# A change to a kernel

A Trainium2 kernel in Tile for eight cores. Each change is traced through the code before it is run; then its result is given, and at the end why.

## The inputs

From the reference program:

~~~python
D_MODEL = 1024
BATCH = 1
SEQ = 1024
DEPTH = 1
N_META = 16
BLOCK = 128
FRONT = BLOCK
BR_WIDTH = D_MODEL // 2
N_BRANCH = 4
HG_HEADS = 4
HG_DK = BR_WIDTH // HG_HEADS
SB_HEADS = 8
SB_DH = BR_WIDTH // SB_HEADS
POOL_WINDOWS = (2, 4, 8, 16)
POOL_GROUP = BR_WIDTH // len(POOL_WINDOWS)
CONV_WIDTH = 3
D_FF = 4 * D_MODEL
N_SPLIT = 11
IN_COLS = N_SPLIT * BR_WIDTH + N_BRANCH * D_MODEL
EPS = 1e-6
kernel_name = "hybrid_hgrn2_pool_stickbreak_shortconv"
F32 = jnp.float32
_drawn_inputs = setup_float32
def setup_float32(seed: int = 0) -> dict:
    key = jax.random.key(0)
    ks = jax.random.split(key, 16)
    def nrm(k, shape, fan_in):
        return jax.random.normal(k, shape, F32) * (fan_in ** -0.5)
    def gain(k, shape, s=0.02):
        return 1.0 + s * jax.random.normal(k, shape, F32)
    return {
        "x": jax.random.normal(ks[0], (BATCH, SEQ, D_MODEL), F32),
        "meta_tokens": jax.random.normal(ks[1], (N_META, D_MODEL), F32),
        "lb_logits": 0.5 * jax.random.normal(ks[2], (DEPTH, BR_WIDTH), F32),
        "norm1_g": gain(ks[3], (DEPTH, D_MODEL)),
        "w_in": nrm(ks[4], (DEPTH, D_MODEL, IN_COLS), D_MODEL),
        "hg_norm_g": gain(ks[5], (DEPTH, BR_WIDTH)),
        "pool_w": nrm(ks[6], (DEPTH, len(POOL_WINDOWS), POOL_GROUP, POOL_GROUP), POOL_GROUP),
        "pool_scale": gain(ks[7], (DEPTH, BR_WIDTH), 0.1),
        "conv_w": nrm(ks[8], (DEPTH, CONV_WIDTH, BR_WIDTH), CONV_WIDTH),
        "w_branch": nrm(ks[9], (DEPTH, N_BRANCH, BR_WIDTH, D_MODEL), BR_WIDTH),
        "w_o": nrm(ks[10], (DEPTH, D_MODEL, D_MODEL), D_MODEL),
        "norm2_g": gain(ks[11], (DEPTH, D_MODEL)),
        "w_up": nrm(ks[12], (DEPTH, D_MODEL, D_FF), D_MODEL),
        "w_down": nrm(ks[13], (DEPTH, D_FF, D_MODEL), D_FF),
        "final_norm_g": gain(ks[14], (D_MODEL,)),
    }
def setup_float32(seed=0):
    import zlib
    import numpy as np
    out = dict(_drawn_inputs(seed))
    spreads = {}
    factors = {'meta_tokens': 2.864,
     'norm1_g': 2.753,
     'hg_norm_g': 64.0,
     'norm2_g': 11.296,
     'final_norm_g': 8.246,
     'pool_scale': 4.47}
    for name, (base, spread) in spreads.items():
        noise = np.random.default_rng([zlib.crc32(name.encode()), seed]).standard_normal(out[name].shape)
        drawn = base * np.exp(spread * noise) if base else spread * noise
        out[name] = __import__('jax').numpy.asarray(drawn.astype(out[name].dtype))
    for name, factor in factors.items():
        out[name] = (out[name] * factor).astype(out[name].dtype)
    return out
def setup_inputs():
    return {k: jnp.asarray(v).astype(jnp.bfloat16) for k, v in setup_float32(0).items()}
~~~

## The kernel

This version passes the check below. Parts that the changes do not touch are left out, as marked.

~~~python
import numpy as np
import ml_dtypes
import concourse.bass as bass
from concourse import mybir
ACT = mybir.ActivationFunctionType
ALU = mybir.AluOpType
BF = mybir.dt.bfloat16
F32 = mybir.dt.float32
GROUPS = [list(range(8))]
EPS = 1e-6
LEVELS = (32, 16, 8, 4, 2, 1)
WINDOWS = (2, 4, 8, 16)
LATER = 400
C_ID = 0
C_M = C_ID + 128
C_BAND = C_M + 448
C_BPREV = C_BAND + 64
C_BMETA = C_BPREV + 64
C_SUF = C_BMETA + 64
C_CHI = C_SUF + 128
C_ONE = C_CHI + 2
C_NEG = C_ONE + 128
C_MASK = C_NEG + 128
C_PAR = C_MASK + 896
C_SEL = C_PAR + 128
C_N = C_SEL + 64
def _tables():
    t = np.zeros((8, 128, C_N), np.float32)
    i = np.arange(128)
    for pid in range(8):
# ... lines 31 to 63 left out
    return t.astype(ml_dtypes.bfloat16)
def input_shard_spec():
    return {}
def kernel(tc, ins, outs):
    nc = tc.nc
    out = outs[0]
    pid = nc.partition_id()
    pair = pid // 2
    half = pid % 2
    tabs = nc.inline_tensor(_tables(), "mixer_tables")
    w_in = ins["w_in"][0].rearrange("(k p) f -> p k f", p=128)
    x = ins["x"][0]
    def a2a(stream, *pairs):
        with tc.collective(replica_groups=GROUPS, shared_outs=[d[:] for d, _ in pairs], sems=1, stream=stream) as cc:
            (recv,) = cc.sems
            inc = 0
            for d, s in pairs:
                inc += cc.remote_dma_broadcast_einops(d[:], s[:], remote_sem=recv, rearrange="R p S f -> S p R f")
            cc.wait_inc(recv, inc, acquire=[d[:] for d, _ in pairs])
    def after(later, earlier, sync=False):
        cls = mybir.DependencyClass.Sync if sync else mybir.DependencyClass.NoSync
        tc.add_manual_dep(later.ins, earlier.ins.name, mybir.DependencyInfo(cls, mybir.DependencyReason.DATA), reason="order")
    from contextlib import ExitStack
    with ExitStack() as es:
        cp = es.enter_context(tc.sbuf_pool(name="const", bufs=1))
        wp = es.enter_context(tc.sbuf_pool(name="wts", bufs=2))
        pp = es.enter_context(tc.psum_pool(name="mm", bufs=3))
        pt = es.enter_context(tc.psum_pool(name="tp", bufs=2))
        pgp = es.enter_context(tc.psum_pool(name="gt", bufs=1))
        pa = es.enter_context(tc.psum_pool(name="acc", bufs=2))
        ct = cp.tile([128, C_N], BF, name="ct")
        vrow = cp.tile([8, 128], BF, name="vrow")
        vrow2 = cp.tile([13, 128], BF, name="vrow2")
        fg = cp.tile([128, 1024], BF, name="fg")
        vcol = cp.tile([128, 21], F32, name="vcol")
        neghalf = cp.tile([128, 1], F32, name="neghalf")
        g_recv = cp.tile([128, 8, 512], BF, name="g_recv")
        b_recv = [cp.tile([128, 8, 64], BF, name=f"b_recv{i}") for i in range(3)]
        xr = cp.tile([128, 1024], BF, name="xr")
        s_recv = cp.tile([128, 8, 128], BF, name="s_recv")
# ... lines 104 to 107 left out
        def slot(pool, parts, tag="wslot", bufs=None):
            t = pool.tile([128, 8, 1024], BF, name="wslot", tag=tag, bufs=bufs)
            for lo_, hi_, src in parts:
                nc.sync.dma_start(out=t[:, lo_:hi_, :], in_=src)
            return t
        def up_slot(pool, q):
            t = pool.tile([128, 8, 1024], BF, name="wslot", tag="wslot")
            for v in range(4):
                nc.sync.dma_start(out=t[:, :, 256 * v:256 * v + 256], in_=wu_r[:, :, 1024 * q + 256 * v:1024 * q + 256 * v + 256])
            return t
        def dn_slot(pool, q):
            return slot(pool, [(2 * v, 2 * v + 2, wd_r[:, 8 * q + 2 * v:8 * q + 2 * v + 2, :]) for v in range(4)])
        ident = ct[:, C_ID:C_ID + 128]
        with ExitStack() as e1:
            ep = e1.enter_context(tc.sbuf_pool(name="early", bufs=1))
            sp = e1.enter_context(tc.sbuf_pool(name="p1", bufs=1))
            rp = e1.enter_context(tc.sbuf_pool(name="ring", bufs=2))
            fl = ep.tile([128, 9, 128], F32, name="fl")
            hi = ep.tile([128, 9, 128], BF, name="nhi")
            lo = ep.tile([128, 9, 128], BF, name="nlo")
            hO = ep.tile([128, 8, 512], BF, name="hO")
            hH = ep.tile([128, 8, 8, 2], BF, name="hH")
            w_tc = ep.tile([128, 8, 448], BF, name="w_tc")
            w_own = ep.tile([128, 5, 8, 128], BF, name="w_own")
            w_qk = ep.tile([128, 8, 128], BF, name="w_qk")
            xm = ep.tile([16, 1024], BF, name="xm")
            hA = sp.tile([128, 9 * 1024 + 64], BF, name="hA")
            hS = hA[:, 0:9216].rearrange("p (r k t) -> p r k t", r=9, k=8)
            w_gt = sp.tile([128, 8, 512], BF, name="w_gt")
            w_pool = sp.tile([128, 128], BF, name="w_pool")
            xall = wp.tile([128, 8, 1024], BF, name="xall", tag="xs", bufs=1)
            ctr = tabs[bass.ds(pid, 1), :, :].rearrange("o p c -> (o p) c")
            def wload(dst, seg, width, idx):
                nc.sync.dma_start(out=dst, in_=w_in[:, :, bass.ds(idx * width + 512 * seg, width)])
            def xload(r):
                nc.sync.dma_start(out=xall[:, r, :], in_=x[128 * r:128 * r + 128, :])
            xload(0)
# ... lines 145 to 158 left out
            nc.sync.dma_start(out=ct[:, 128:C_N], in_=ctr[:, 128:C_N])
            nc.sync.dma_start(out=vrow2[0:8, :], in_=ins["norm2_g"][0].rearrange("(k p) -> k p", p=128))
            nc.sync.dma_start(out=vrow2[8:9, :], in_=ins["hg_norm_g"][0:1, bass.ds(pair * 128, 128)])
            nc.sync.dma_start(out=vrow2[9:10, :], in_=ins["pool_scale"][0:1, bass.ds(pair * 128, 128)])
            nc.sync.dma_start(out=vrow2[10:13, :], in_=ins["conv_w"][0][:, bass.ds(pair * 128, 128)])
            for n, seg in enumerate((0, 3, 10, 8, 9)):
                wload(w_own[:, (0, 1, 4, 2, 3)[n]], seg, 128, pair)
            nc.sync.dma_start(out=w_pool[:], in_=ins["pool_w"][0][bass.ds(pair, 1)].rearrange("o c d -> (o c) d"))
            nc.sync.dma_start(out=w_gt[:], in_=w_in[:, :, bass.ds(pid * 512 + 5632, 512)])
            nc.sync.dma_start(out=xr[:], in_=x[bass.ds(pid * 128, 128), :])
            w_b1 = slot(wp, [(4 * n + 2 * v, 4 * n + 2 * v + 2, wbr[n + 2, 256 * v:256 * v + 256].rearrange("(k p) d -> p k d", p=128)) for n in range(2) for v in range(2)])
            w_b0 = slot(wp, [(4 * n + 2 * v, 4 * n + 2 * v + 2, wbr[n, 256 * v:256 * v + 256].rearrange("(k p) d -> p k d", p=128)) for n in range(2) for v in range(2)])
            nc.sync.dma_start(out=fg[:], in_=ins["final_norm_g"][:].unsqueeze(0).to_broadcast([128, 1024]))
            w_u = []
            b_send = [sp.tile([128, 8, 64], BF, name=f"b_send{i}") for i in range(3)]
            nc.gpsimd.memset(neghalf[:], -0.5)
            vps = pt.tile([128, 8, 128], BF, name="vps", tag="tp")
            nc.tensor.transpose(vps[:, 0, 0:8], vrow[:], ident[0:8, 0:8])
            nc.vector.tensor_copy(vcol[:, 0:8], vps[:, 0, 0:8])
            vip = sp.tile([128, 8, 256], BF, name="vip")
            vv = sp.tile([128, 8, 128], BF, name="vv")
            vv_m = sp.tile([128, 2, 64], BF, name="vv_m")
            vip_m = sp.tile([16, 256], BF, name="vip_m")
            qT = sp.tile([128, 1024], BF, name="qT")
            kT = sp.tile([128, 1040], BF, name="kT")
            keeps = [sp.tile([128, 1042], F32, name=f"keep{v}") for v in range(2)]
            nc.gpsimd.memset(hS[:, 0, :, 0:112], 0.0)
            nc.gpsimd.memset(fl[:, 8, :], 0.0)
            nc.gpsimd.memset(vv_m[:], 0.0)
            nc.gpsimd.memset(qT[64:128, :], 0.0)
            nc.gpsimd.memset(kT[64:128, :], 0.0)
            nc.gpsimd.memset(hA[:, 9216:9280], 0.0)
            for v in range(2):
                nc.gpsimd.memset(keeps[v][:, 1040:1042], 1.0)
            gbc = vcol[:, 0:8].unsqueeze(2).to_broadcast([128, 8, 128])
            def norm_T(src, rows, dst):
                hb = ep.tile([128, 1024], BF, name="hb", tag="hb", bufs=2)
                ss = rp.tile([128, 1], F32, name="ss", tag="ss", bufs=3)
                nc.scalar.activation(hb[0:rows, :], src, ACT.Square, accum_out=ss[0:rows])
                ms = rp.tile([128, 1], F32, name="ms", tag="ms", bufs=3)
                nc.vector.tensor_scalar(ms[0:rows], ss[0:rows], 1.0 / 1024, EPS, ALU.mult, ALU.add)
                rs = rp.tile([128, 1], F32, name="rs", tag="rs", bufs=3)
                nc.gpsimd.tensor_tensor(rs[0:rows], ms[0:rows], neghalf[0:rows, 0:1], ALU.pow)
                nc.vector.tensor_scalar(hb[0:rows], src, rs[0:rows], None, ALU.mult)
                tp = pt.tile([128, 8, 128], BF, name="tpA", tag="tp")
                for k in range(8):
                    nc.tensor.transpose(tp[:, k, 0:rows], hb[0:rows, 128 * k:128 * k + 128], ident[0:rows, 0:rows])
                nc.vector.tensor_tensor(dst, tp[:, :, 0:rows], gbc[:, :, 0:rows], ALU.mult)
            par = ct[:, C_PAR:C_PAR + 128].rearrange("p (a b) -> p a b", a=2)
            def block(b):
                rows = 16 if b < 0 else 128
                ps = pp.tile([128, 512], F32, name="psB", tag="mm")
                for k in range(8):
                    lhs = hS[:, 0, k, 112:128] if b < 0 else hS[:, b + 1, k, :]
                    nc.tensor.matmul(ps[0:rows, 0:448], lhs, w_tc[:, k, :], start=(k == 0), stop=(k == 7))
                if b < 0:
                    vtmp, vsrc0 = vv_m[0:16], vmt[0:16, 8, :]
                    nc.scalar.copy(vip_m[:], ps[0:16, 64:320])
                    nc.scalar.copy(fl[0:16, 8, :], ps[0:16, 320:448])
                else:
                    vtmp, vsrc0 = vv[:, b, :].rearrange("p (a b) -> p a b", a=2), vmt[:, b, :]
                    nc.vector.tensor_copy(fl[:, b, :], ps[:, 320:448])
                    nc.scalar.copy(vip[:, b, :], ps[:, 64:320])
                nc.vector.tensor_copy(vsrc0, ps[0:rows, 0:64])
                nc.gpsimd.tensor_tensor(vtmp, vsrc0.unsqueeze(1).to_broadcast([rows, 2, 64]), par[0:rows], ALU.mult)
            vmt = ep.tile([128, 9, 64], BF, name="vmt")
            def qk(b0, n):
                ps = pp.tile([128, 512], F32, name="psQ", tag="mm")
                for k in range(8):
                    rhs = hS[:, 0, k, 112:128] if b0 < 0 else hS[:, b0 + 1:b0 + 5, k, :]
                    nc.tensor.matmul(ps[:, 0:n], w_qk[:, k, :], rhs, start=(k == 0), stop=(k == 7))
                c0 = 0 if b0 < 0 else 16 + 128 * b0
                if b0 >= 0:
                    nc.scalar.copy(qT[0:64, c0 - 16:c0 - 16 + n], ps[0:64, 0:n])
                nc.vector.tensor_copy(kT[0:64, c0:c0 + n], ps[64:128, 0:n])
            def win(off):
                return hA[:, bass.ds(off, 1024)].rearrange("p (k t) -> p k t", k=8)
            for b in range(8):
# ... lines 237 to 242 left out
                if b > 2:
                    for r in (range(0, 4) if b == 3 else [b]):
                        nc.vector.tensor_copy(hO[:, :, 64 * r:64 * r + 64], win(half * 64 + 1024 * (r + 1))[:, :, 0:64])
                        nc.vector.tensor_copy(hH[:, :, r, :], win(half * 960 + (1024 * (r + 1) + 62 - 960))[:, :, 0:2])
                if b == 3:
                    qk(0, 512)
            qk(4, 512)
            vps2 = pt.tile([128, 8, 128], BF, name="vps2", tag="tp")
            nc.tensor.transpose(vps2[:, 0, 0:13], vrow2[:], ident[0:13, 0:13])
            nc.vector.tensor_copy(vcol[:, 8:21], vps2[:, 0, 0:13])
            chi = cp.tile([128, 2], F32, name="chi")
            nc.vector.tensor_copy(chi[:], ct[:, C_CHI:C_CHI + 2])
            def own(n, view, width):
                ps = pp.tile([128, 512], F32, name="psO", tag="mm")
                for k in range(8):
                    nc.tensor.matmul(ps[:, 0:width], w_own[:, n, k, :], view(k), start=(k == 0), stop=(k == 7))
                return ps
            full = lambda k: hO[:, k, :]
            halo = lambda k: hH[:, k, :, :]
            hq = sp.tile([128, 512], BF, name="hq")
            hk = sp.tile([128, 512], BF, name="hk")
            hg = sp.tile([128, 512], BF, name="hg")
            i_own = sp.tile([128, 4, 128], BF, name="i_own")
            kt = sp.tile([128, 9, 128], BF, name="kt")
# ... lines 267 to 269 left out
            sb_out = sp.tile([128, 8, 128], BF, name="sb_out")
            sbp = {}
            def stick(i):
                W = 16 + 128 * (i + 1)
                o0 = 1040 - W
                keep = keeps[i % 2]
                am = rp.tile([128, 1040], BF, name="am", tag="am")
                at = rp.tile([128, 9, 128], BF, name="at", tag="at")
                sgs = []
                for lo_, hi_ in ((0, 400), (400, 912), (912, 1040)):
                    hi_ = min(hi_, W)
                    if hi_ <= lo_:
                        continue
                    zp = pp.tile([128, 512], F32, name="zp", tag="mm")
                    last = hi_ == W
                    nc.tensor.matmul(zp[:, 0:hi_ - lo_], qT[:, 128 * i:128 * i + 128], kT[:, lo_:hi_], start=True, stop=not last)
                    if last:
                        nc.tensor.matmul(zp[:, hi_ - lo_ - 128:hi_ - lo_], ident, ct[:, C_NEG:C_NEG + 128], start=False, stop=True)
                    sgs.append(nc.scalar.activation(keep[:, o0 + lo_:o0 + hi_], zp[:, 0:hi_ - lo_], ACT.Sigmoid, scale=-0.125))
                nc.vector.tensor_tensor_scan(keep[:, o0:1040][:, ::-1], keep[:, o0:1040][:, ::-1], keep[:, o0:1040][:, ::-1], 1.0, ALU.mult, ALU.bypass)
                (nc.gpsimd if i < 4 else nc.vector).tensor_tensor(am[:, 0:W], keep[:, o0 + 1:1041], keep[:, o0:1040], ALU.subtract)
                tp = pt.tile([128, 8, 128], BF, name="tpS", tag="tp")
                for j in range(i + 1):
                    nc.tensor.transpose(tp[:, j, :], am[:, 16 + 128 * j:144 + 128 * j], ident)
                if i < 7:
                    nc.tensor.transpose(tp[:, i + 1, :], am[:, 0:128], ident)
                    nc.scalar.copy(at[:, 0:i + 2, :], tp[:, 0:i + 2, :])
                else:
                    tpm = pt.tile([128, 8, 128], BF, name="tpM", tag="tp")
                    nc.tensor.transpose(tpm[:, 0, :], am[:, 0:128], ident)
                    nc.scalar.copy(at[:, 0:8, :], tp[:])
                    nc.vector.tensor_copy(at[:, 8, :], tpm[:, 0, :])
                if i % 4 == 0:
                    sbp[0] = pa.tile([128, 512], F32, name="oS", tag="acc")
                op = sbp[0]
                o = op[:, 128 * (i % 4):128 * (i % 4) + 128]
                for j in range(i + 1):
                    nc.tensor.matmul(o, vv[:, j, :], at[:, j, :], start=(j == 0), stop=False)
                nc.tensor.matmul(o, vv_m[:].rearrange("p a b -> p (a b)"), at[:, i + 1, :], start=False, stop=True)
                if i % 4 == 3:
                    nc.scalar.copy(sb_out[:, i - 3:i + 1, :], op[:].rearrange("p (a b) -> p a b", a=4))
                return sgs
# ... lines 312 to 318 left out
            psI = pp.tile([128, 512], F32, name="psI", tag="mm")
# ... lines 320 to 323 left out
            psK = pp.tile([128, 512], F32, name="psK", tag="mm")
            for j in range(8):
                nc.tensor.matmul(psK[:, 64 * j:64 * j + 64], kt[:, j, :], sel, start=True, stop=True)
            nc.vector.tensor_copy(hk[:], psK[:])
            nc.vector.tensor_copy(hi[:], nl[:])
            nc.vector.tensor_tensor(lo[:], nl[:], hi[:], ALU.subtract)
            kh = kt
            es_ = sp.tile([128, 9, 128], BF, name="es_")
            for q in range(2):
                pe = pp.tile([128, 512], F32, name="pes", tag="mm")
                nc.tensor.matmul(pe[:], ct[:, C_SUF:C_SUF + 128], hi[:, 4 * q:4 * q + 4, :], start=True, stop=False)
                nc.tensor.matmul(pe[:], ct[:, C_SUF:C_SUF + 128], lo[:, 4 * q:4 * q + 4, :], start=False, stop=True)
                nc.scalar.activation(es_[:, 4 * q:4 * q + 4, :], pe[:].rearrange("p (a b) -> p a b", a=4), ACT.Exp, scale=-1.0)
            pe = pp.tile([128, 512], F32, name="pem", tag="mm")
            nc.tensor.matmul(pe[0:16, 0:128], ct[0:16, C_SUF:C_SUF + 16], hi[0:16, 8, :], start=True, stop=False)
            nc.tensor.matmul(pe[0:16, 0:128], ct[0:16, C_SUF:C_SUF + 16], lo[0:16, 8, :], start=False, stop=True)
            nc.scalar.activation(es_[0:16, 8, :], pe[0:16, 0:128], ACT.Exp, scale=-1.0)
            pd = pp.tile([128, 512], F32, name="pd", tag="mm")
# ... lines 342 to 344 left out
            dec = sp.tile([128, 16], F32, name="dec")
            exps = [nc.scalar.activation(dec[:], pd[:, 0:16], ACT.Exp, scale=-1.0)]
            kh2 = sp.tile([128, 2, 8, 128], BF, name="kh2")
# ... lines 348 to 350 left out
            E = sp.tile([128, 7, 512], BF, name="E")
            for j in range(8):
                pe = pp.tile([128, 512], F32, name="pe", tag="mm")
                nc.tensor.matmul(pe[:, 0:448], hi[:, j, :], ct[:, C_M:C_M + 448], start=True, stop=False)
                nc.tensor.matmul(pe[:, 0:448], lo[:, j, :], ct[:, C_M:C_M + 448], start=False, stop=True)
                exps.append(nc.scalar.activation(E[:, :, 64 * j:64 * j + 64], pe[:, 0:448].rearrange("p (l t) -> p l t", l=7), ACT.Exp, scale=-1.0))
            s_own = sp.tile([128, 8, 128], BF, name="s_own")
            um = pp.tile([128, 512], F32, name="um", tag="mm")
            nc.tensor.matmul(um[:, 0:128], kh[0:16, 8, :], vip_m[:, 0:128], start=True, stop=True)
            s_f = [sp.tile([128, 2, 128], F32, name="s_f", tag="s_f", bufs=2) for _ in range(8)]
            nc.vector.tensor_copy(s_f[0][:, 0, :], um[:, 0:128])
            for c in range(15):
                if c % 4 == 0:
                    up_ = pa.tile([128, 512], F32, name="up_", tag="acc")
                o = up_[:, 128 * (c % 4):128 * (c % 4) + 128]
                j = c // 2
                n = c + 1
                nc.tensor.matmul(o, kh2[:, c % 2, j, :], vip[:, j, 0:128], start=True, stop=True)
                nc.vector.scalar_tensor_tensor(s_f[n // 2][:, n % 2, :], s_f[c // 2][:, c % 2, :], dec[:, c:c + 1], o, ALU.mult, ALU.add)
                if n % 2 == 1:
                    nc.scalar.copy(s_own[:, n // 2, :], s_f[n // 2][:, bass.ds(half, 1), :].rearrange("p o v -> p (o v)"))
            cv = sp.tile([128, 8, 66], BF, name="cv")
            u = sp.tile([128, 8, 66], BF, name="u")
            for view, lo_, w_ in ((full, 2, 64), (halo, 0, 2)):
                pc = own(4, view, 8 * w_)
                nc.scalar.copy(cv[:, :, lo_:lo_ + w_], pc[:, 0:8 * w_].rearrange("p (a b) -> p a b", a=8))
                ph = own(2, view, 8 * w_)
                nc.vector.tensor_tensor(u[:, :, lo_:lo_ + w_], ph[:, 0:8 * w_].rearrange("p (a b) -> p a b", a=8), cv[:, :, lo_:lo_ + w_], ALU.mult)
            y0 = rp.tile([128, 8, 64], F32, name="y0", tag="f32", bufs=2)
            y1 = rp.tile([128, 8, 64], F32, name="y1", tag="f32", bufs=2)
            nc.vector.tensor_scalar(y0[:], u[:, :, 2:66], vcol[:, 20:21], None, ALU.mult)
            nc.vector.scalar_tensor_tensor(y1[:], u[:, :, 1:65], vcol[:, 19:20], y0[:], ALU.mult, ALU.add)
            nc.vector.scalar_tensor_tensor(y0[:], u[:, :, 0:64], vcol[:, 18:19], y1[:], ALU.mult, ALU.add)
            nc.vector.tensor_tensor(b_send[2][:].rearrange("p a b -> p (a b)"), own(3, full, 512)[:], y0[:].rearrange("p a b -> p (a b)"), ALU.mult)
            pu = pp.tile([128, 512], F32, name="pu", tag="mm")
            for j in range(8):
                o = pu[:, 64 * j:64 * j + 64]
                nc.tensor.matmul(o, vip[:, j, 128:256], ct[:, C_BAND:C_BAND + 64], start=True, stop=False)
                if j == 0:
                    nc.tensor.matmul(o, vip_m[:, 128:256], ct[0:16, C_BMETA:C_BMETA + 64], start=False, stop=True)
                else:
                    nc.tensor.matmul(o, vip[:, j - 1, 128:256], ct[:, C_BPREV:C_BPREV + 64], start=False, stop=True)
            uT = sp.tile([128, 512], BF, name="uT", tag="usq")
            nc.vector.tensor_copy(uT[:], pu[:])
            py = pp.tile([128, 512], F32, name="py", tag="mm")
            nc.tensor.matmul(py[:], w_pool[:], uT[:], start=True, stop=True)
            nc.scalar.activation(b_send[1][:].rearrange("p a b -> p (a b)"), py[:], ACT.Copy, scale=vcol[:, 17:18])
            a2a("b", (b_recv[2], b_send[2]), (b_recv[1], b_send[1]))
            g_send = wp.tile([128, 8, 512], BF, name="g_send", tag="xs", bufs=1)
            with tc.high_priority(offset=-LATER):
                for r in range(8):
                    pg = pgp.tile([128, 512], F32, name="pg", tag="gt")
                    for k in range(8):
                        nc.tensor.matmul(pg[:], hS[:, r + 1, k, :], w_gt[:, k, :], start=(k == 0), stop=(k == 7))
                    nc.scalar.activation(g_send[:, r, :], pg[:], ACT.Tanh, scale=0.5)
            a2a("g", (g_recv, g_send))
            QK = E
            for l, s in enumerate(LEVELS):
                v = lambda a: a.rearrange("p (g two s) -> p g two s", two=2, s=s)
                nc.vector.tensor_tensor(v(QK[:, l, :])[:, :, 0, :], v(E[:, l, :])[:, :, 0, :], v(hk[:])[:, :, 0, :], ALU.mult)
                nc.vector.tensor_tensor(v(QK[:, l, :])[:, :, 1, :], v(E[:, l, :])[:, :, 1, :], v(hq[:])[:, :, 1, :], ALU.mult)
            qb = E[:, 6, :]
            nc.vector.tensor_tensor(qb, E[:, 6, :], hq[:], ALU.mult)
            oT = pa.tile([128, 512], F32, name="oH", tag="acc")
            for pr in range(4):
                for sg in stick(4 + pr):
                    for e_ in exps:
                        after(sg, e_)
                c0 = 128 * pr
                pm = sp.tile([128, 7, 128], BF, name="pm", tag="pm", bufs=2)
                for g, ls in enumerate(((0, 1, 2, 3), (4, 5, 6))):
                    sc = pp.tile([128, 512], F32, name="sc", tag="mm")
# ... lines 423 to 435 left out
            sq = sp.tile([128, 512], BF, name="sq", tag="usq")
            nc.scalar.activation(sq[:], oT[:], ACT.Square)
            pn = pp.tile([128, 512], F32, name="pn", tag="mm")
            for pr in range(4):
                nc.tensor.matmul(pn[:, pr:pr + 1], sq[:, 128 * pr:128 * pr + 128], ct[:, C_ONE:C_ONE + 1], start=True, stop=True)
            mso = rp.tile([128, 4], F32, name="mso", tag="ss", bufs=3)
            rsf = rp.tile([128, 4], F32, name="rsf", tag="ms", bufs=3)
            rsb = sp.tile([128, 2, 4], BF, name="rsb")
# ... lines 444 to 447 left out
            rso = pp.tile([128, 512], F32, name="rso", tag="mm")
            for pr in range(4):
                for v in range(2):
                    nc.tensor.matmul(rso[:, 128 * pr:128 * pr + 128], rsb[:, v, pr:pr + 1].to_broadcast([128, 128]), ident, start=(v == 0), stop=(v == 1))
            og = rp.tile([128, 512], F32, name="og", tag="f32", bufs=2)
            nc.vector.scalar_tensor_tensor(og[:], oT[:], vcol[:, 16:17], hg[:], ALU.mult, ALU.mult)
            nc.vector.tensor_tensor(b_send[0][:].rearrange("p a b -> p (a b)"), og[:], rso[:], ALU.mult)
            a2a("h", (b_recv[0], b_send[0]))
        with ExitStack() as e2:
            dq = e2.enter_context(tc.sbuf_pool(name="p2w", bufs=6, reuse_waits="tile"))
            dp = e2.enter_context(tc.sbuf_pool(name="p2", bufs=1, reuse_waits="tile"))
            s_sum = dp.tile([128, 4, 128], BF, name="s_sum")
            for q in range(4):
                if q == 2:
                    w_o = slot(wp, [(2 * v, 2 * v + 2, wo_r[:, 2 * v:2 * v + 2, :]) for v in range(4)], tag="xs", bufs=1)
                w_u.append(up_slot(dq, q))
            w_dn = [dn_slot(dq, 0), dn_slot(dq, 1)]
            mixT = dp.tile([128, 8, 128], BF, name="mixT")
            x1 = dp.tile([128, 1024], F32, name="x1")
            junk2 = dp.tile([128, 1024], BF, name="junk2")
            ssp = dp.tile([128, 8], F32, name="ssp")
            nc.vector.tensor_tensor(s_sum[:], s_recv[:].rearrange("p (a two) t -> p a two t", two=2)[:, :, 0, :], s_recv[:].rearrange("p (a two) t -> p a two t", two=2)[:, :, 1, :], ALU.add)
            prods = [dp.tile([128, 4, 512], BF, name="prod", tag="prod", bufs=2) for _ in range(2)]
            for n, hf in [(n, hf) for n in (3, 1, 2, 0) for hf in range(2)]:
                cs = slice(512 * hf, 512 * hf + 512)
                pb = pp.tile([128, 512], F32, name="pb", tag="mm")
# ... lines 474 to 481 left out
            for hf in range(2):
                mt = pp.tile([128, 512], F32, name="mt", tag="mm")
# ... lines 484 to 488 left out
            x1b = dp.tile([128, 1024], BF, name="x1b")
            h2T = dp.tile([128, 8, 128], BF, name="h2T")
            g2 = vcol[:, 8:16].unsqueeze(2).to_broadcast([128, 8, 128])
            for hf in range(2):
                cs = slice(512 * hf, 512 * hf + 512)
                po = pp.tile([128, 512], F32, name="po", tag="mm")
# ... lines 495 to 497 left out
                tp = pt.tile([128, 8, 128], BF, name="tpH", tag="tp")
# ... lines 499 to 502 left out
                nc.scalar.activation(junk2[:, cs], x1[:, cs], ACT.Square, accum_out=ssp[:, hf:hf + 1])
            def norm_scale(col, expo):
                nc.vector.tensor_tensor(ssp[:, col + 2:col + 3], ssp[:, col:col + 1], ssp[:, col + 1:col + 2], ALU.add)
                nc.vector.tensor_scalar(ssp[:, col + 2:col + 3], ssp[:, col + 2:col + 3], 1.0 / 1024, EPS, ALU.mult, ALU.add)
                if expo == -1:
                    nc.vector.reciprocal(ssp[:, col + 3:col + 4], ssp[:, col + 2:col + 3])
                else:
                    nc.gpsimd.tensor_tensor(ssp[:, col + 3:col + 4], ssp[:, col + 2:col + 3], neghalf[:, 0:1], ALU.pow)
                return ssp[:, col + 3:col + 4]
            r2 = norm_scale(0, -1)
            aT = dp.tile([128, 32, 128], BF, name="aT")
            for g in range(8):
                pu_ = pp.tile([128, 512], F32, name="pu_", tag="mm")
# ... lines 516 to 519 left out
                rl = dp.tile([128, 512], BF, name="rl", tag="rl", bufs=2)
                nc.scalar.activation(rl[:], pu_[:], ACT.Relu)
                nc.vector.tensor_tensor(aT[:, 4 * g:4 * g + 4, :].rearrange("p a b -> p (a b)"), rl[:], rl[:], ALU.mult)
            for hf in range(2):
                cs = slice(512 * hf, 512 * hf + 512)
                dn = pa.tile([128, 512], F32, name="dn", tag="acc")
                for m in range(32):
                    nc.tensor.matmul(dn[:], aT[:, m, :], w_dn[m // 8][:, m % 8, cs], start=(m == 0), stop=(m == 31))
                nc.vector.scalar_tensor_tensor(x1[:, cs], dn[:], r2, x1[:, cs], ALU.mult, ALU.add)
                nc.scalar.activation(junk2[:, cs], x1[:, cs], ACT.Square, accum_out=ssp[:, 4 + hf:5 + hf])
            rs3 = norm_scale(4, -0.5)
            of = dp.tile([128, 1024], BF, name="of")
            nc.vector.scalar_tensor_tensor(of[:], x1[:], rs3, fg[:], ALU.mult, ALU.mult)
            oall = wp.tile([128, 8, 1024], BF, name="oall", tag="xs", bufs=1)
            with tc.collective(replica_groups=GROUPS, shared_outs=[oall[:]], sems=1) as cc:
                (recv,) = cc.sems
                inc = cc.remote_dma_broadcast_einops(oall[:], of[:], remote_sem=recv, repeat="R p f -> S p R f")
                cc.wait_inc(recv, inc, acquire=[oall[:]])
            for q in range(2):
                nc.sync.dma_start(out=out[0, 512 * q:512 * q + 512, :].rearrange("(r p) f -> p r f", p=128), in_=oall[:, 4 * q:4 * q + 4, :])
~~~

## The check

Each version is built for the chip and then run in the instruction-level simulator with its race detector on. The run must end, and the outputs must be finite and agree with the reference within bounds. A version can fail by a data race, a semaphore race, a deadlock, NaN or inf, wrong values, a read of memory that it has not written, or a refusal by the build. The simulator fills memory that was never written with NaN and refuses most reads of bytes that still belong to an earlier tile. Tile gives a tile its slot at its first write; tiles of one tag take their slots in the order in which the code first writes them, while other ready work may be reordered; a deadlock over slots is found when the kernel is built.

## Change 1, to the kernel above

~~~diff
--- before.py
+++ after.py
@@ -2,6 +2,7 @@
 import ml_dtypes
 import concourse.bass as bass
 from concourse import mybir
+from concourse.replica_groups import PhysicalAddress, get_dma_mask_from_physical, logical_to_physical_core_id
 ACT = mybir.ActivationFunctionType
 ALU = mybir.AluOpType
 BF = mybir.dt.bfloat16
@@ -10,7 +11,7 @@
 EPS = 1e-6
 LEVELS = (32, 16, 8, 4, 2, 1)
 WINDOWS = (2, 4, 8, 16)
-LATER = 400
+LATER = 150
 C_ID = 0
 C_M = C_ID + 128
 C_BAND = C_M + 448
@@ -110,8 +111,8 @@
             for lo_, hi_, src in parts:
                 nc.sync.dma_start(out=t[:, lo_:hi_, :], in_=src)
             return t
-        def up_slot(pool, q):
-            t = pool.tile([128, 8, 1024], BF, name="wslot", tag="wslot")
+        def up_slot(pool, q, tag="wslot", bufs=None):
+            t = pool.tile([128, 8, 1024], BF, name="wslot", tag=tag, bufs=bufs)
             for v in range(4):
                 nc.sync.dma_start(out=t[:, :, 256 * v:256 * v + 256], in_=wu_r[:, :, 1024 * q + 256 * v:1024 * q + 256 * v + 256])
             return t
@@ -123,13 +124,15 @@
             sp = e1.enter_context(tc.sbuf_pool(name="p1", bufs=1))
             rp = e1.enter_context(tc.sbuf_pool(name="ring", bufs=2))
             fl = ep.tile([128, 9, 128], F32, name="fl")
-            hi = ep.tile([128, 9, 128], BF, name="nhi")
             lo = ep.tile([128, 9, 128], BF, name="nlo")
-            hO = ep.tile([128, 8, 512], BF, name="hO")
-            hH = ep.tile([128, 8, 8, 2], BF, name="hH")
-            w_tc = ep.tile([128, 8, 448], BF, name="w_tc")
-            w_own = ep.tile([128, 5, 8, 128], BF, name="w_own")
-            w_qk = ep.tile([128, 8, 128], BF, name="w_qk")
+            early = [wp.tile([128, 8192], BF, name=f"early{v}", tag=f"u{v}", bufs=1) for v in range(2)]
+            hO = early[0][:, 0:4096].rearrange("p (k t) -> p k t", k=8)
+            w_tc = early[0][:, 4096:7680].rearrange("p (k c) -> p k c", k=8)
+            hH = early[0][:, 7680:7808].rearrange("p (k r t) -> p k r t", k=8, r=8)
+            w_own = early[1][:, 0:5120].rearrange("p (n k c) -> p n k c", n=5, k=8)
+            w_qk = early[1][:, 5120:6144].rearrange("p (k c) -> p k c", k=8)
+            hi = early[1][:, 6144:7296].rearrange("p (j c) -> p j c", j=9)
+            vmt = early[1][:, 7296:7872].rearrange("p (j c) -> p j c", j=9)
             xm = ep.tile([16, 1024], BF, name="xm")
             hA = sp.tile([128, 9 * 1024 + 64], BF, name="hA")
             hS = hA[:, 0:9216].rearrange("p (r k t) -> p r k t", r=9, k=8)
@@ -170,8 +173,13 @@
             w_b0 = slot(wp, [(4 * n + 2 * v, 4 * n + 2 * v + 2, wbr[n, 256 * v:256 * v + 256].rearrange("(k p) d -> p k d", p=128)) for n in range(2) for v in range(2)])
             nc.sync.dma_start(out=fg[:], in_=ins["final_norm_g"][:].unsqueeze(0).to_broadcast([128, 1024]))
             w_u = []
+            vv_w = rp.tile([128, 512], BF, name="vv_w", tag="am")
             b_send = [sp.tile([128, 8, 64], BF, name=f"b_send{i}") for i in range(3)]
             nc.gpsimd.memset(neghalf[:], -0.5)
+            warm = pgp.tile([128, 512], F32, name="warm", tag="gt")
+            nc.vector.memset(vv_w[:], 0.0)
+            for _ in range(12):
+                nc.tensor.matmul(warm[:], vv_w[:, 0:128], vv_w[:], start=True, stop=True)
             vps = pt.tile([128, 8, 128], BF, name="vps", tag="tp")
             nc.tensor.transpose(vps[:, 0, 0:8], vrow[:], ident[0:8, 0:8])
             nc.vector.tensor_copy(vcol[:, 0:8], vps[:, 0, 0:8])
@@ -192,9 +200,9 @@
                 nc.gpsimd.memset(keeps[v][:, 1040:1042], 1.0)
             gbc = vcol[:, 0:8].unsqueeze(2).to_broadcast([128, 8, 128])
             def norm_T(src, rows, dst):
-                hb = ep.tile([128, 1024], BF, name="hb", tag="hb", bufs=2)
+                hb = ep.tile([128, 1152], BF, name="hb", tag="hb", bufs=2)[:, 0:1024]
                 ss = rp.tile([128, 1], F32, name="ss", tag="ss", bufs=3)
-                nc.scalar.activation(hb[0:rows, :], src, ACT.Square, accum_out=ss[0:rows])
+                nc.scalar.activation(xr[0:rows, :], src, ACT.Square, accum_out=ss[0:rows])
                 ms = rp.tile([128, 1], F32, name="ms", tag="ms", bufs=3)
                 nc.vector.tensor_scalar(ms[0:rows], ss[0:rows], 1.0 / 1024, EPS, ALU.mult, ALU.add)
                 rs = rp.tile([128, 1], F32, name="rs", tag="rs", bufs=3)
@@ -217,11 +225,10 @@
                     nc.scalar.copy(fl[0:16, 8, :], ps[0:16, 320:448])
                 else:
                     vtmp, vsrc0 = vv[:, b, :].rearrange("p (a b) -> p a b", a=2), vmt[:, b, :]
-                    nc.vector.tensor_copy(fl[:, b, :], ps[:, 320:448])
+                    nc.scalar.copy(fl[:, b, :], ps[:, 320:448])
                     nc.scalar.copy(vip[:, b, :], ps[:, 64:320])
-                nc.vector.tensor_copy(vsrc0, ps[0:rows, 0:64])
+                nc.scalar.copy(vsrc0, ps[0:rows, 0:64])
                 nc.gpsimd.tensor_tensor(vtmp, vsrc0.unsqueeze(1).to_broadcast([rows, 2, 64]), par[0:rows], ALU.mult)
-            vmt = ep.tile([128, 9, 64], BF, name="vmt")
             def qk(b0, n):
                 ps = pp.tile([128, 512], F32, name="psQ", tag="mm")
                 for k in range(8):
@@ -287,7 +294,7 @@
                         nc.tensor.matmul(zp[:, hi_ - lo_ - 128:hi_ - lo_], ident, ct[:, C_NEG:C_NEG + 128], start=False, stop=True)
                     sgs.append(nc.scalar.activation(keep[:, o0 + lo_:o0 + hi_], zp[:, 0:hi_ - lo_], ACT.Sigmoid, scale=-0.125))
                 nc.vector.tensor_tensor_scan(keep[:, o0:1040][:, ::-1], keep[:, o0:1040][:, ::-1], keep[:, o0:1040][:, ::-1], 1.0, ALU.mult, ALU.bypass)
-                (nc.gpsimd if i < 4 else nc.vector).tensor_tensor(am[:, 0:W], keep[:, o0 + 1:1041], keep[:, o0:1040], ALU.subtract)
+                (nc.gpsimd if i < 6 else nc.vector).tensor_tensor(am[:, 0:W], keep[:, o0 + 1:1041], keep[:, o0:1040], ALU.subtract)
                 tp = pt.tile([128, 8, 128], BF, name="tpS", tag="tp")
                 for j in range(i + 1):
                     nc.tensor.transpose(tp[:, j, :], am[:, 16 + 128 * j:144 + 128 * j], ident)
@@ -328,7 +335,7 @@
             nc.vector.tensor_copy(hi[:], nl[:])
             nc.vector.tensor_tensor(lo[:], nl[:], hi[:], ALU.subtract)
             kh = kt
-            es_ = sp.tile([128, 9, 128], BF, name="es_")
+            es_ = ep.tile([128, 9, 128], BF, name="es_", tag="hb", bufs=2)
             for q in range(2):
                 pe = pp.tile([128, 512], F32, name="pes", tag="mm")
                 nc.tensor.matmul(pe[:], ct[:, C_SUF:C_SUF + 128], hi[:, 4 * q:4 * q + 4, :], start=True, stop=False)
@@ -357,7 +364,7 @@
             s_own = sp.tile([128, 8, 128], BF, name="s_own")
             um = pp.tile([128, 512], F32, name="um", tag="mm")
             nc.tensor.matmul(um[:, 0:128], kh[0:16, 8, :], vip_m[:, 0:128], start=True, stop=True)
-            s_f = [sp.tile([128, 2, 128], F32, name="s_f", tag="s_f", bufs=2) for _ in range(8)]
+            s_f = [sp.tile([128, 2, 128], F32, name="s_f", tag="s_f", bufs=3) for _ in range(8)]
             nc.vector.tensor_copy(s_f[0][:, 0, :], um[:, 0:128])
             for c in range(15):
                 if c % 4 == 0:
@@ -368,34 +375,7 @@
                 nc.tensor.matmul(o, kh2[:, c % 2, j, :], vip[:, j, 0:128], start=True, stop=True)
                 nc.vector.scalar_tensor_tensor(s_f[n // 2][:, n % 2, :], s_f[c // 2][:, c % 2, :], dec[:, c:c + 1], o, ALU.mult, ALU.add)
                 if n % 2 == 1:
-                    nc.scalar.copy(s_own[:, n // 2, :], s_f[n // 2][:, bass.ds(half, 1), :].rearrange("p o v -> p (o v)"))
-            cv = sp.tile([128, 8, 66], BF, name="cv")
-            u = sp.tile([128, 8, 66], BF, name="u")
-            for view, lo_, w_ in ((full, 2, 64), (halo, 0, 2)):
-                pc = own(4, view, 8 * w_)
-                nc.scalar.copy(cv[:, :, lo_:lo_ + w_], pc[:, 0:8 * w_].rearrange("p (a b) -> p a b", a=8))
-                ph = own(2, view, 8 * w_)
-                nc.vector.tensor_tensor(u[:, :, lo_:lo_ + w_], ph[:, 0:8 * w_].rearrange("p (a b) -> p a b", a=8), cv[:, :, lo_:lo_ + w_], ALU.mult)
-            y0 = rp.tile([128, 8, 64], F32, name="y0", tag="f32", bufs=2)
-            y1 = rp.tile([128, 8, 64], F32, name="y1", tag="f32", bufs=2)
-            nc.vector.tensor_scalar(y0[:], u[:, :, 2:66], vcol[:, 20:21], None, ALU.mult)
-            nc.vector.scalar_tensor_tensor(y1[:], u[:, :, 1:65], vcol[:, 19:20], y0[:], ALU.mult, ALU.add)
-            nc.vector.scalar_tensor_tensor(y0[:], u[:, :, 0:64], vcol[:, 18:19], y1[:], ALU.mult, ALU.add)
-            nc.vector.tensor_tensor(b_send[2][:].rearrange("p a b -> p (a b)"), own(3, full, 512)[:], y0[:].rearrange("p a b -> p (a b)"), ALU.mult)
-            pu = pp.tile([128, 512], F32, name="pu", tag="mm")
-            for j in range(8):
-                o = pu[:, 64 * j:64 * j + 64]
-                nc.tensor.matmul(o, vip[:, j, 128:256], ct[:, C_BAND:C_BAND + 64], start=True, stop=False)
-                if j == 0:
-                    nc.tensor.matmul(o, vip_m[:, 128:256], ct[0:16, C_BMETA:C_BMETA + 64], start=False, stop=True)
-                else:
-                    nc.tensor.matmul(o, vip[:, j - 1, 128:256], ct[:, C_BPREV:C_BPREV + 64], start=False, stop=True)
-            uT = sp.tile([128, 512], BF, name="uT", tag="usq")
-            nc.vector.tensor_copy(uT[:], pu[:])
-            py = pp.tile([128, 512], F32, name="py", tag="mm")
-            nc.tensor.matmul(py[:], w_pool[:], uT[:], start=True, stop=True)
-            nc.scalar.activation(b_send[1][:].rearrange("p a b -> p (a b)"), py[:], ACT.Copy, scale=vcol[:, 17:18])
-            a2a("b", (b_recv[2], b_send[2]), (b_recv[1], b_send[1]))
+                    nc.gpsimd.tensor_copy(s_own[:, n // 2, :], s_f[n // 2][:, bass.ds(half, 1), :].rearrange("p o v -> p (o v)"))
             g_send = wp.tile([128, 8, 512], BF, name="g_send", tag="xs", bufs=1)
             with tc.high_priority(offset=-LATER):
                 for r in range(8):
@@ -404,15 +384,45 @@
                         nc.tensor.matmul(pg[:], hS[:, r + 1, k, :], w_gt[:, k, :], start=(k == 0), stop=(k == 7))
                     nc.scalar.activation(g_send[:, r, :], pg[:], ACT.Tanh, scale=0.5)
             a2a("g", (g_recv, g_send))
+            def conv_pool():
+                cv = sp.tile([128, 8, 66], BF, name="cv")
+                u = sp.tile([128, 8, 66], BF, name="u")
+                for view, lo_, w_ in ((full, 2, 64), (halo, 0, 2)):
+                    pc = own(4, view, 8 * w_)
+                    nc.scalar.copy(cv[:, :, lo_:lo_ + w_], pc[:, 0:8 * w_].rearrange("p (a b) -> p a b", a=8))
+                    ph = own(2, view, 8 * w_)
+                    nc.vector.tensor_tensor(u[:, :, lo_:lo_ + w_], ph[:, 0:8 * w_].rearrange("p (a b) -> p a b", a=8), cv[:, :, lo_:lo_ + w_], ALU.mult)
+                y0 = rp.tile([128, 8, 64], F32, name="y0", tag="f32", bufs=2)
+                y1 = rp.tile([128, 8, 64], F32, name="y1", tag="f32", bufs=2)
+                nc.vector.tensor_scalar(y0[:], u[:, :, 2:66], vcol[:, 20:21], None, ALU.mult)
+                nc.vector.scalar_tensor_tensor(y1[:], u[:, :, 1:65], vcol[:, 19:20], y0[:], ALU.mult, ALU.add)
+                nc.vector.scalar_tensor_tensor(y0[:], u[:, :, 0:64], vcol[:, 18:19], y1[:], ALU.mult, ALU.add)
+                nc.vector.tensor_tensor(b_send[2][:].rearrange("p a b -> p (a b)"), own(3, full, 512)[:], y0[:].rearrange("p a b -> p (a b)"), ALU.mult)
+                pu = pp.tile([128, 512], F32, name="pu", tag="mm")
+                for j in range(8):
+                    o = pu[:, 64 * j:64 * j + 64]
+                    nc.tensor.matmul(o, vip[:, j, 128:256], ct[:, C_BAND:C_BAND + 64], start=True, stop=False)
+                    if j == 0:
+                        nc.tensor.matmul(o, vip_m[:, 128:256], ct[0:16, C_BMETA:C_BMETA + 64], start=False, stop=True)
+                    else:
+                        nc.tensor.matmul(o, vip[:, j - 1, 128:256], ct[:, C_BPREV:C_BPREV + 64], start=False, stop=True)
+                uT = sp.tile([128, 512], BF, name="uT", tag="usq")
+                nc.vector.tensor_copy(uT[:], pu[:])
+                py = pp.tile([128, 512], F32, name="py", tag="mm")
+                nc.tensor.matmul(py[:], w_pool[:], uT[:], start=True, stop=True)
+                nc.scalar.activation(b_send[1][:].rearrange("p a b -> p (a b)"), py[:], ACT.Copy, scale=vcol[:, 17:18])
+                a2a("b", (b_recv[2], b_send[2]), (b_recv[1], b_send[1]))
             QK = E
             for l, s in enumerate(LEVELS):
                 v = lambda a: a.rearrange("p (g two s) -> p g two s", two=2, s=s)
                 nc.vector.tensor_tensor(v(QK[:, l, :])[:, :, 0, :], v(E[:, l, :])[:, :, 0, :], v(hk[:])[:, :, 0, :], ALU.mult)
-                nc.vector.tensor_tensor(v(QK[:, l, :])[:, :, 1, :], v(E[:, l, :])[:, :, 1, :], v(hq[:])[:, :, 1, :], ALU.mult)
+                nc.gpsimd.tensor_tensor(v(QK[:, l, :])[:, :, 1, :], v(E[:, l, :])[:, :, 1, :], v(hq[:])[:, :, 1, :], ALU.mult)
             qb = E[:, 6, :]
             nc.vector.tensor_tensor(qb, E[:, 6, :], hq[:], ALU.mult)
             oT = pa.tile([128, 512], F32, name="oH", tag="acc")
             for pr in range(4):
+                if pr == 2:
+                    conv_pool()
                 for sg in stick(4 + pr):
                     for e_ in exps:
                         after(sg, e_)
@@ -454,13 +464,13 @@
             nc.vector.tensor_tensor(b_send[0][:].rearrange("p a b -> p (a b)"), og[:], rso[:], ALU.mult)
             a2a("h", (b_recv[0], b_send[0]))
         with ExitStack() as e2:
-            dq = e2.enter_context(tc.sbuf_pool(name="p2w", bufs=6, reuse_waits="tile"))
+            dq = e2.enter_context(tc.sbuf_pool(name="p2w", bufs=4, reuse_waits="tile"))
             dp = e2.enter_context(tc.sbuf_pool(name="p2", bufs=1, reuse_waits="tile"))
             s_sum = dp.tile([128, 4, 128], BF, name="s_sum")
             for q in range(4):
                 if q == 2:
                     w_o = slot(wp, [(2 * v, 2 * v + 2, wo_r[:, 2 * v:2 * v + 2, :]) for v in range(4)], tag="xs", bufs=1)
-                w_u.append(up_slot(dq, q))
+                w_u.append(up_slot(wp, q, tag=f"u{q}", bufs=1) if q < 2 else up_slot(dq, q))
             w_dn = [dn_slot(dq, 0), dn_slot(dq, 1)]
             mixT = dp.tile([128, 8, 128], BF, name="mixT")
             x1 = dp.tile([128, 1024], F32, name="x1")
@@ -533,7 +543,14 @@
             oall = wp.tile([128, 8, 1024], BF, name="oall", tag="xs", bufs=1)
             with tc.collective(replica_groups=GROUPS, shared_outs=[oall[:]], sems=1) as cc:
                 (recv,) = cc.sems
-                inc = cc.remote_dma_broadcast_einops(oall[:], of[:], remote_sem=recv, repeat="R p f -> S p R f")
-                cc.wait_inc(recv, inc, acquire=[oall[:]])
+                for arm in tc.SwitchCoreId([mybir.EngineType.Pool]):
+                    node, rank = int(arm) // 128, arm.logical % 8
+                    first = arm.logical - rank
+                    phys = [logical_to_physical_core_id(first + r, node) for r in range(8)]
+                    masks = [get_dma_mask_from_physical(ph, phys[0]) for ph in phys]
+                    to = PhysicalAddress.from_phys(phys[0])
+                    cc.remote_dma(oall[:, rank, :], of[:], remote_sem=recv, dma_engine_mask=masks[rank], pid=to.pnc, routing_id=to.rid)
+                    if rank == 0:
+                        cc.wait_inc(recv, sum(m.bit_count() for m in masks), acquire=[oall[:]])
             for q in range(2):
                 nc.sync.dma_start(out=out[0, 512 * q:512 * q + 512, :].rearrange("(r p) f -> p r f", p=128), in_=oall[:, 4 * q:4 * q + 4, :])
~~~

### Trace

1. The hunks, in the diff's order:
- Three names are imported; `LATER` goes from 400 to 150 (priority of the gate matmuls).
- `up_slot` gains `tag` and `bufs`.
- `hO`, `w_tc`, `hH`, `w_own`, `w_qk`, `hi` and `vmt` become views of `early[0]`, `early[1]`, tiles of `wp` with tags `u0`, `u1`, one slot each.
- `vv_w` (tag `am`) and `warm` (PSUM tag `gt`) are added with a memset and 12 matmuls.
- `hb` grows to 1152 columns; the Square in `norm_T` writes `xr[0:rows, :]` instead of `hb`.
- Three evacuations in `block` move to ScalarE; `stick` subtracts on GpSimd for i < 6.
- `es_` joins tag `hb`; `s_f` has 3 slots; the `s_own` copy moves to GpSimd.
- Convolution and pool become `conv_pool()`, called at `pr == 2`; `a2a("b", ...)` moves with them. Half of the QK products move to GpSimd.
- `p2w` has 4 slots; `w_u[0]`, `w_u[1]` use `u0`, `u1`.
- The final broadcast becomes a send to `phys[0]`; only rank 0 waits.

2. View bounds. In `early[0]`: 8·512 = 4096, then 8·448 = 3584 to 7680, then 8·8·2 = 128 to 7808, below 8192. In `early[1]`: 5·8·128 = 5120, 1024 to 6144, 1152 to 7296, 576 to 7872. Nothing overlaps. Every old name is rebound to a view before the loads that use it.

3. Reuse of `u0`, `u1`. The second tiles under those tags are `w_u[0]` and `w_u[1]`, first written in `e2`. All readers of the early views, `own` in `conv_pool` included, come earlier in the code, and none depends on `w_u`. The slot wait has no cycle.

4. Space. Seven early tiles freed 8192 + 7168 + 256 + 10240 + 2048 + 2304 + 1152 = 31360 bytes per partition against 32768 added. `hb` adds 2·256, `es_` frees 2304, `s_f` adds 1024: growth is 640 bytes in `e1`. In `e2`, two 16 KiB slots move from `p2w` to `wp`. Growth is small and some allocations are left out, so no total follows.

5. Warm-up. `nc.vector.memset(vv_w[:], 0.0)` writes all 512 columns before the matmuls read them. `warm[:]` spans one 2 KiB bank, each matmul has `start=True`, and nobody reads it; the next `gt` tile is `pg`. The first `am` tile waits for the release of `vv_w` only when it needs that slot. Closed.

6. Does the new Square destination harm `xr`? The loading line is unchanged and stands before the definition of `norm_T`: `nc.sync.dma_start(out=xr[:], in_=x[bass.ds(pid * 128, 128), :])`. Every call of `norm_T` must come after its definition, hence after this load in program order. The new line is `nc.scalar.activation(xr[0:rows, :], src, ACT.Square, accum_out=ss[0:rows])`. Tile tracks write-after-write in program order, so the Square waits for the load and then overwrites it. This is no race.

7. Trips of that line. The call lines are left out, but `rows` is 16 for the meta block and 128 for a sequence block. A call with 128 rows replaces all 1024 columns of all partitions; the last such call leaves the squares of its source there. No printed line reloads `xr`. Its bf16 values are finite.

8. Who needs `xr`? The printed lines only create, load and now scribble on it. `xr` holds this core's 128 rows of `x`, the residual that `x1` needs; `xall` shares tag `xs` with `g_send` and cannot supply it in `e2`. The lines forming `x1` are left out, so the reader is inferred from the load's purpose. With squares in its place, `x1` would receive a non-negative quantity belonging to another block, and norm 2, the feed-forward part and the output all follow from `x1`. The size of the error depends on how far the scaled mixer output exceeds `x`.

9. Moved evacuations. The ScalarE copies read PSUM and write SBUF: legal. `fl[:, b, :]` and `vmt[:, b, :]` are still written before their readers. The GpSimd operations (`am`, `s_own`, the QK half) have only SBUF operands, `keep`, `s_f`, `E`, `hq`; the Trainium skill says GpSimd cannot touch PSUM, and none does.

10. `es_` under `hb`: 9·128 = 1152 columns equals the new width, and the last norms precede it. Columns of block 8 are written on 16 rows and `kh[0:16, 8, :]` uses 16 rows. `s_f` with three slots only loosens the ring.

11. `conv_pool` at `pr == 2`. It allocates `mm` and `f32` tiles in short chains; `usq` has `uT` first and `sq` later, both in code order. `b_send[1]` and `b_send[2]` are written before `a2a("b", ...)`, and the `b_recv` reads come in `e2`. The gate exchange does not depend on it; every core runs one order, so no cycle appears.

12. The last exchange. Each rank sends `of` to `oall[:, rank, :]` on `phys[0]`. Eight slices fill rank 0, whose wait sums the bit counts of the eight masks. On ranks 1 to 7 nothing lands, yet the closing `dma_start` reads `oall[:, 4 * q:4 * q + 4, :]`, in the slot `w_o` held. Is that a refused stale read? If every core's read is policed it is fault G, before any comparison. The helper's treatment of `shared_outs` on the seven other cores, and which core's output counts, are not shown, so this stays possible rather than certain. On rank 0 the acquire covers the whole tile.

13. Weighing. The overwrite of `xr` in steps 6 to 8 happens on every schedule and on rank 0 too; its printed order leaves no doubt, only the reader is unseen. The unfilled `oall` on seven cores would come first if the simulator objects, but rests on unshown behaviour. The forecast is a finite output computed from a damaged residual, with the stale read as the second candidate.

Verdict before the run: it gives wrong values (chance of passing: 14 in 100).

### Result

The version read memory that it had not written, or went out of bounds.

~~~text
concourse.bass_interp.WorkerFailure: Worker process crashed during simulation: 2 (exit code 1), 3 (exit code 1)
Worker 2 raised RuntimeError: Attempt to read data for sbuf tensor oall_1781 (id: 156) accessed memory that's potentially conflicting with
- wslot_1250 (line 110, id: 131)
(The other workers' errors are in this exception's `raised`, and on stderr.)
~~~

## Trying a fix

Step 12 found it: on worker 2 the closing stores read `oall_1781`, still holding `wslot_1250` (`w_o`, allocated at line 110). Every core stores all of `out`, so a repair must fill `oall` on all eight. The `xr` overwrite of steps 6 to 8 is cured too.

~~~diff
--- before.py
+++ after.py
@@ -203,5 +203,5 @@
                 hb = ep.tile([128, 1152], BF, name="hb", tag="hb", bufs=2)[:, 0:1024]
                 ss = rp.tile([128, 1], F32, name="ss", tag="ss", bufs=3)
-                nc.scalar.activation(xr[0:rows, :], src, ACT.Square, accum_out=ss[0:rows])
+                nc.scalar.activation(hb[0:rows, :], src, ACT.Square, accum_out=ss[0:rows])
                 ms = rp.tile([128, 1], F32, name="ms", tag="ms", bufs=3)
                 nc.vector.tensor_scalar(ms[0:rows], ss[0:rows], 1.0 / 1024, EPS, ALU.mult, ALU.add)
@@ -544,13 +544,6 @@
             with tc.collective(replica_groups=GROUPS, shared_outs=[oall[:]], sems=1) as cc:
                 (recv,) = cc.sems
-                for arm in tc.SwitchCoreId([mybir.EngineType.Pool]):
-                    node, rank = int(arm) // 128, arm.logical % 8
-                    first = arm.logical - rank
-                    phys = [logical_to_physical_core_id(first + r, node) for r in range(8)]
-                    masks = [get_dma_mask_from_physical(ph, phys[0]) for ph in phys]
-                    to = PhysicalAddress.from_phys(phys[0])
-                    cc.remote_dma(oall[:, rank, :], of[:], remote_sem=recv, dma_engine_mask=masks[rank], pid=to.pnc, routing_id=to.rid)
-                    if rank == 0:
-                        cc.wait_inc(recv, sum(m.bit_count() for m in masks), acquire=[oall[:]])
+                inc = cc.remote_dma_broadcast_einops(oall[:], of[:], remote_sem=recv, repeat="R p f -> S p R f")
+                cc.wait_inc(recv, inc, acquire=[oall[:]])
             for q in range(2):
                 nc.sync.dma_start(out=out[0, 512 * q:512 * q + 512, :].rearrange("(r p) f -> p r f", p=128), in_=oall[:, 4 * q:4 * q + 4, :])
~~~

Each sender pushes `of` into its slice on every receiver, and each core's stores wait for the full count, so no byte of `w_o` is read. The squares return to `hb`, which the scaling then overwrites, and `xr` keeps the residual. Neither edit adds space. The remaining risk is a fault in the moved work, `conv_pool` or the shared early tiles, that the refused read hid; the trace found none there. Chance of passing: 85 in 100.

The patched version passed the check.

The run confirms that the refusal is gone; the patched version was not run on a chip. Restoring the broadcast cures the fault but gives up the send to one core. The cause's "must fill `oall` on all eight" is too strong: storing `out` on rank 0 only would also avoid the read, though nothing printed says whether the other cores' `out` may be left unwritten. That harm follows from the `xr` overwrite is a guess at left-out lines, and no run tested that edit alone.

## Why change 1 failed

The rule that decides: the simulator refuses most reads of bytes that still belong to an earlier tile, here the closing stores' read of `oall`. It comes from the check's statement. Before the change, `repeat="R p f -> S p R f"` filled all eight slices on every core, and `acquire=[oall[:]]` held each core's stores until they had arrived. After it, every send goes to `phys[0]`, so on the other seven cores nothing writes `oall`. The `wait_inc` in rank 0's arm only announces a count; the join pads the other arms up to it, so the stores there are released without any data having landed.

On a chip the failing version would store leftover weights to `out` on cores 1 to 7; whether that harms depends on whether their `out` is used, which no printed line says.

The trace in hindsight. Step 12 reached the cause: "On ranks 1 to 7 nothing lands, yet the closing `dma_start` reads". It then called this "possible rather than certain", and step 13 ranked it second. The check's text states that the simulator refuses most reads of bytes belonging to an earlier tile; `w_o` and `oall` print the same tag with `bufs=1`, and the final loop runs unguarded on every core. That made the refusal the first candidate, and it precedes any comparison of values.

Steps 6 to 8 found that the Square overwrites `xr` after its load; the overwrite is printed, the reader of `xr` is not. In the old kernel the Square wrote `hb`, which protected `xr`, and the patched version writes `hb` again. Step 8 says that the squares belong to another block; that fails on a core whose own 128 rows are the last block that `norm_T` handles.

Step 4's sums recount correctly: 31360 freed, 32768 added, growth 640 bytes in `e1`. Step 1 miscounts: two copy lines in `block` move to ScalarE, `fl[:, b, :]` and `vsrc0`, not three; the copy of `vip` was there already. That slip does not bear on the result.

To carry over. When a broadcast to all cores becomes a send to one, check on every other core who writes the receive tile before each unguarded read of it, and which earlier tile held its slot. If no core-local write or arriving send fills the tile, most reads of it are refused whether or not an earlier tile held those bytes.
